# A change to a kernel

A Trainium2 kernel in raw Bass. Each change is traced through the code before it is run; then its result is given, and at the end why.

## The inputs

From the reference program:

~~~python
D_MODEL = 1024
BATCH = 1
SEQ = 512
DEPTH = 1
DEC_BATCH = 8
DEC_SEQ = 8
PAST_LEN = 4096
PAGE_SIZE = 128
ATT_HEADS = 4
ATT_HEAD_DIM = 64
ATT_V_DIM = 2 * ATT_HEAD_DIM
ATT_WIDTH = ATT_HEADS * ATT_V_DIM
SSD_HEADS = 8
SSD_HEAD_DIM = 64
SSD_WIDTH = SSD_HEADS * SSD_HEAD_DIM
SSD_GROUPS = 2
D_STATE = 128
CONV_W = 4
CONV_DIM = SSD_WIDTH + 2 * SSD_GROUPS * D_STATE
SSD_CHUNK = 128
MIX_WIDTH = ATT_WIDTH + SSD_WIDTH
IN_WIDTH = 3 * ATT_WIDTH + SSD_WIDTH + CONV_DIM + SSD_HEADS
SPLITS = [ATT_WIDTH, 2 * ATT_WIDTH, 3 * ATT_WIDTH, 3 * ATT_WIDTH + SSD_WIDTH,
          3 * ATT_WIDTH + SSD_WIDTH + CONV_DIM]
D_FF = 4 * D_MODEL
N_BUCKETS = 32
MAX_DISTANCE = 128
MAX_EXACT = N_BUCKETS // 2
Q_BLOCK = 128
EPS = 1e-6
kernel_name = "hymba_diffattn_ssd_decoder_step"
F32 = jnp.float32
~~~

The reference program's inputs, by name, type and shape:

~~~text
x_prompt: float32 [1, 512, 1024]
x_sample: float32 [8, 8, 1024]
cache_k: float32 [1, 320, 128, 4, 2, 64]
cache_v: float32 [1, 320, 128, 4, 128]
state_conv: float32 [1, 8, 3, 1024]
state_ssm: float32 [1, 8, 8, 64, 128]
page_table: int32 [8, 32]
c_prompt: float32 [1, 1024]
c_sample: float32 [8, 1024]
rel_bias: float32 [32, 4]
w_ada: float32 [1, 1024, 6144]
b_ada: float32 [1, 6144]
g_mix: float32 [1, 1024]
g_ffn: float32 [1, 1024]
w_in: float32 [1, 1024, 3080]
w_out: float32 [1, 1024, 1024]
lam_q1: float32 [1, 64]
lam_k1: float32 [1, 64]
lam_q2: float32 [1, 64]
lam_k2: float32 [1, 64]
subln_g: float32 [1, 128]
conv_w: float32 [1, 4, 1024]
conv_b: float32 [1, 1024]
dt_bias: float32 [1, 8]
a_log: float32 [1, 8]
d_skip: float32 [1, 8]
ssd_norm_g: float32 [1, 512]
w_up: float32 [1, 1024, 4096]
w_down: float32 [1, 4096, 1024]
g_final: float32 [1024]
~~~

## The kernel

This version passes the check below. Parts that the changes do not touch are left out, as marked.

~~~python
from contextlib import ExitStack
import concourse.bass as bass
from concourse import mybir
F32 = mybir.dt.float32
F32R = mybir.dt.float32r
I32 = mybir.dt.int32
ALU = mybir.AluOpType
ACT = mybir.ActivationFunctionType
AX = mybir.AxisListType.X
P = 128
D = 1024
KT = D // P
TP, NB, DT = 512, 8, 8
TS = NB * DT
T = TP + TS
HF = T // 2
MT = TP // P
PAGES, PAGE = 32, 128
H, HD, VD = 4, 64, 128
SH, SP_, NS, GR = 8, 64, 128, 2
# ... lines 21 to 28 left out
IP = 4
SLOTS = 4
SLOT = KT * IT
XPW = 3 + TP + NB * (DT + 3)
C_BADA, C_GMIX, C_GFFN, C_GFIN, C_CB, C_CW, C_SSD, C_SUB = 0, 48, 56, 64, 72, 80, 112, 116
NROW = 117
# ... lines 35 to 38 left out
class Tally:
    def __init__(self, sem):
        self.sem, self.n = sem, 0
    def up(self, ins):
        ins.then_inc(self.sem, 1)
        self.n = self.n + 1
def link(eng, ins, tally):
    tally.up(ins)
    eng.wait_ge(tally.sem, tally.n)
def program(nc, a, o, scratch):
    ctx = ExitStack()
    with ctx:
# ... lines 51 to 53 left out
        def S(name):
            if name not in sems:
                sems[name] = ctx.enter_context(nc.semaphore(name))
            return sems[name]
        SETUP_ACT = {"silu_exp": 1, "alog_exp": 2, "lam_exp": 3}
# ... lines 59 to 65 stand in the diff
            return sb(name, shape), rounded
        ring, ring_r = twin("ring", [P, SLOTS * SLOT])
        xT, xT_r = twin("xT", [P, KT, T])
        hT, hT_r = twin("hT", [P, KT, T])
        mix, mix_r = twin("mix", [P, KT, T])
        cst = sb("cst", [P, K_N])
        cols = sb("cols", [P, NROW])
        mod = sb("mod", [P, 48, 9])
        g1 = sb("g1", [P, KT, 9])
        g2 = sb("g2", [P, KT, 9])
        rs = sb("rs", [P, T])
        cT = sb("cT", [P, KT, 9])
        small = sb("small", [P, 64])
        rows = sb("rows", [P, 3, T])
        ptab = rows[32:33, :, :].rearrange("p r t -> p (r t)")[:, 0:NB * PAGES].bitcast(I32)
        tok = sb("tok", [P, 5, 3, SH])
        dec = sb("dec", [P, SH, MT + NB])
        arena, arena_r = twin("arena", [P, 27230])
        def at(off, *shape, parts=P, of=arena):
            n = 1
            for s in shape:
                n *= s
            v = of[0:parts, off:off + n]
            if len(shape) == 2:
                v = v.rearrange("p (a b) -> p a b", b=shape[1])
            if len(shape) == 3:
                v = v.rearrange("p (a b c) -> p a b c", b=shape[1], c=shape[2])
            if len(shape) == 4:
                v = v.rearrange("p (a b c d) -> p a b c d", b=shape[1], c=shape[2], d=shape[3])
            return v
        def at_r(off, *shape):
            return at(off, *shape, of=arena_r)
        kT = at(0, H, T)
        vtk = at(2304, 5, H * VD)
# ... lines 100 to 102 left out
        xp = at(8448, 8, XPW)
        qT = at(13272, H, TP)
        TMP = 15320
        xtok = at(TMP, 5, D)
# ... lines 107 to 126 left out
        xdt = at(TMP, 5, SH * SP_)
        xw = at(TMP + 2560, 5, SH * SP_)
# ... lines 129 to 136 stand in the diff
        xws = xw[0:TS, MT, :]
# ... lines 138 to 144 left out
        qcur = at(DEC + 13440, H, 32)
# ... lines 146 to 156 stand in the diff
        wdth, wdtl = at_r(TMP + 11440, KT, SH), at_r(TMP + 9856, KT, SH)
        mh, ml = hT_r, mix_r
        odt = at(14000, 2, H * TS)
        ytok = at(0, 2, D)
        ident = cst[:, K_ID:K_ID + P]
        ones = cst[:, K_ONE:K_ONE + P]
        bk = [ctx.enter_context(nc.psum_tensor(f"bank{i}", [P, 512], F32)) for i in range(8)]
        def ffn_banks(ph, c, t):
            b = 4 * ph if c is None else 4 * ((c + 1 + ph) % 2)
            return bk[b + 2 * t], bk[b + 2 * t + 1]
        n_in = 12
        N_ADA1, N_ADA2 = 8, 16
        I_IN = N_ADA1
# ... lines 170 to 175 left out
        I_LAST = I_LOOP + 16 * (NB - 1)
        I_OUT = I_LAST + 8
        I_UP = I_OUT + 4
# ... lines 179 to 193 left out
        def split_high(act, n, i=0, step=0):
            arrived(act, n, i, step)
            if n >= I_OUT + 2 or I_IN + 2 <= n < I_OUT:
                act.wait_ge(S("ring_used"), i * step + (n - 1))
            nc.scalar.activation(high(n), slot(n), ACT.Copy).then_inc(S("w_high"), 1)
        def split_low(v, n, i=0, step=0):
            v.wait_ge(S("w_high"), i * step + (split(n) + 1))
            nc.vector.tensor_tensor(slot_r(n), slot(n), high(n), ALU.subtract).then_inc(S("w_low"), 1)
# ... lines 202 to 325 left out
        by_dve = [sum(1 for kind, _ in tiles[:n] if kind not in "v") for n in range(len(tiles) + 1)]
# ... lines 327 to 330 left out
                tile_sign.append(("ring_used", I_IN + first[kind] + (t // 5 if kind == "v" else t // 2) + 1))
# ... lines 332 to 335 left out
        def _(pool):
# ... lines 337 to 362 left out
            pool.wait_ge(S("ssm_ready"), 1)
# ... lines 364 to 369 stand in the diff
            with pool.Fori(0, NB - 1) as i:
                pool.wait_ge(S("s_ps"), i * 8 + 8)
                pool.wait_ge(S("q_ready"), i + 1)
# ... lines 373 to 402 stand in the diff
# ... lines 403 to 421 left out
# ... lines 422 to 429 stand in the diff
# ... lines 430 to 450 left out
            def dense(bp, bs, w, c0, m, fs, hi, lo, start=True, stop=True):
                for j, f in enumerate(fs):
                    for k, (a_, b_) in enumerate(((w[0], hi), (w[0], lo), (w[1], hi))):
                        s = start and j == 0 and k == 0
                        e = stop and j == len(fs) - 1 and k == 2
                        mm(bp[0:m, 0:HF], a_[:, j, c0:c0 + m], b_[:, f, 0:HF], start=s, stop=e)
                        ins = mm(bs[0:m, 0:HF], a_[:, j, c0:c0 + m], b_[:, f, HF:T], start=s, stop=e)
                return ins
# ... lines 459 to 470 left out
            def conv_ends():
                pe.wait_ge(S("ends_ready"), 8)
                for c in range(8):
                    ins = tr(bk[c // 4][0:27, (c % 4) * P:(c % 4 + 1) * P], gc[:, c, :], ident)
# ... lines 475 to 485 stand in the diff
                    k = I_IN + first["v"] + half
# ... lines 487 to 506 left out
            pe.wait_ge(S("ip_act"), len(tiles))
# ... lines 508 to 609 left out
            def ssd_y(h):
                t, r = h // 2, h % 2
                pe.wait_ge(S("g_ready"), h + 1)
                if r == 0 and t >= 2:
                    pe.wait_ge(S("y_sb"), t - 1)
# ... lines 615 to 629 stand in the diff
                ins = tr(bk[3][:, t * P:(t + 1) * P], prev[:, MT - 1, t * P:(t + 1) * P], ident)
# ... lines 631 to 641 left out
# ... lines 642 to 650 stand in the diff
                    mm(bk[2 * g][:, 0:HF], ones, hT[:, t, 0:HF], start=(t % 2 == 0), stop=(t % 2 == 1))
# ... lines 652 to 664 left out
            def turn_k(n, g, i=None, step=0):
                arrived(pe, n, i, step) if step else arrived(pe, n)
                src = slot(n).rearrange("p (q c) -> p q c", q=IP)
# ... lines 668 to 704 left out
            def turn_p(g, exps):
                if g % 2 == 0 and g < 8:
                    pe.wait_ge(S("exp_done"), exps + (g // 2 + 1))
                bank = bk[4 + 2 * (g % 2)]
# ... lines 709 to 714 left out
            def combine(i, new):
                pe.wait_ge(S("on_ready"), i + 1)
                pe.wait_ge(S("new_sb"), new)
                mm(bk[7][:, P:P + NB * H], on, sel, start=True, stop=True).then_inc(S("od_ps"), 1)
            for g in range(8):
                turn_k(I_DEC + g, g)
                if g >= 1:
# ... lines 722 to 728 stand in the diff
# ... lines 729 to 745 left out
# ... lines 746 to 755 stand in the diff
                    x = 2 * k + t
                    if x >= 2:
                        pe.wait_ge(S("op_sb"), x - 1)
                    bp, bs = bk[2 * (x % 2)], bk[2 * (x % 2) + 1]
# ... lines 760 to 766 stand in the diff
                    pe.wait_ge(S("down_sb"), KT + 2)
                with pe.Fori(0, 2) as i:
                    for k in range(4):
                        w = parts(pe, up + k, i, 4)
                        for t in range(2):
# ... lines 772 to 779 stand in the diff
                        c, kk = k // 2, k % 2
                        pe.wait_ge(S("u_ready"), UH * ph + 8 * (kk + 1))
                        for t in range(2):
                            if kk == 0:
                                pe.wait_ge(S("down_sb"), i * 4 + (KT * ph + 2 * c + t + 1))
                            bp, bs = ffn_banks(ph, c, t)
                            ins = dense(bp, bs, w, t * P, P, range(8 * kk, 8 * kk + 8), uh, ul, kk == 0, kk == 1)
                            if t == 1:
                                ins.then_inc(S("ring_used"), 1)
# ... lines 789 to 799 stand in the diff
                        ins = tr(bk[w % 4][0:n, k * P:(k + 1) * P], hT[:, 4 * half + k, m * P:m * P + n], ident)
                    ins.then_inc(S("yt_ps"), 1)
        @block.scalar
        def _(act):
            step = Tally(S("act_step"))
            def A(out, in_, f, **kw):
                return act.activation(out, in_, f, **kw)
# ... lines 807 to 859 stand in the diff
                    ins = A(qT[:, t, 0:HF], bp[:, 0:HF], ACT.Copy, scale=HD ** -0.5)
                elif kind == "k":
                    ins = A(kT[:, t, 0:HF], bp[:, 0:HF], ACT.Copy)
                elif kind == "v":
                    half, m = t // 5, t % 5
# ... lines 865 to 875 left out
                if 1 <= n <= 8:
# ... lines 877 to 882 left out
                    w0, b0 = cols[:, C_CW + c:C_CW + c + 1], cols[:, C_CB + c:C_CB + c + 1]
# ... lines 884 to 893 left out
                if n == 11:
                    act.wait_ge(S("dt_gap"), 1)
                    A(rows[0:SH, 2, :], rows[0:SH, 2, :], ACT.Exp).then_inc(S("dt_w"), 1)
                    A(small[0:SH, 24:36], small[0:SH, 24:36], ACT.Exp).then_inc(S("dt_w"), 1)
                if 12 <= n <= 15:
                    act.wait_ge(S("ip_act"), 9 + n - 11)
                    act.wait_ge(S("ip_dve"), 9 + n - 11)
# ... lines 901 to 906 stand in the diff
                    for j in range(2):
# ... lines 908 to 910 left out
                        A(pj[:, x % 2, j, 0:nk], bk[2 + 2 * (x % 2) + j][:, 0:nk], ACT.Exp,
                          bias=small[:, 36 + 2 * (x % 2) + j:37 + 2 * (x % 2) + j],
                          accum_out=small[:, 40 + 2 * (x % 2) + j:41 + 2 * (x % 2) + j]).then_inc(S("att_exp"), 1)
                if x >= 1:
                    y = x - 1
                    act.wait_ge(S("att_t"), y + 1)
                    if y >= 2:
# ... lines 918 to 926 stand in the diff
                A(hT[:, 4 + h, 0:TP], hT[:, 4 + h, 0:TP], ACT.Exp, scale=-0.5).then_inc(S("att_r"), 1)
# ... lines 928 to 940 left out
            for b in range(NB):
                act.wait_ge(S("h0t_ps"), b + 1)
# ... lines 943 to 954 stand in the diff
                A(hT[:, t, :], mix[:, 4 + t, :], ACT.Square).then_inc(S("ssd_sq"), 1)
# ... lines 956 to 982 left out
            for page in range(PAGES):
                copy_page(page)
                if page % IP == IP - 1:
# ... lines 986 to 991 stand in the diff
# ... lines 992 to 1000 left out
            link(act, A(odt[:, 1, :], bk[4][:, 0:H * TS], ACT.Ln, scale=1.0 / VD, bias=cst_eps), step)
# ... lines 1002 to 1014 stand in the diff
                    act.wait_ge(S("up_ps"), i * 4 + (8 * ph + x // 2 + 1))
                else:
                    act.wait_ge(S("ring_used"), i * 4 + (n + 1))
# ... lines 1018 to 1030 left out
            for ph in range(2):
                up, down = I_UP + 16 * ph, I_UP + 16 * ph + 8
# ... lines 1033 to 1037 left out
                if ph == 0:
                    with act.Fori(0, 2) as i:
                        for k in range(4):
                            split_high(act, down + k + 2, i, 4)
# ... lines 1042 to 1049 stand in the diff
                    .then_inc(S("h_prompt"), 1)
# ... lines 1051 to 1057 left out
        def _(v):
            step = Tally(S("dve_step"))
            def L(ins):
                link(v, ins, step)
            def bc(ap, shape):
                return ap.to_broadcast(shape)
# ... lines 1064 to 1066 left out
            v.memset(small[:, 62:63], 0.0).then_inc(S("eps_ready"), 1)
# ... lines 1068 to 1073 stand in the diff
            v.tensor_tensor(ctmp[0:9, :], ctmp[0:9, :], crow[0:9, :], ALU.mult).then_inc(S("setup_dve"), 1)
            v.wait_ge(S("setup_act"), SETUP_ACT["alog_exp"])
# ... lines 1076 to 1089 stand in the diff
            L(v.tensor_copy(small[:, 20:24], bk[6][:, 4:8]))
            L(v.tensor_tensor(small[:, 17:18], small[:, 19:20], small[:, 18:19], ALU.subtract))
            v.tensor_scalar(small[:, 17:18], small[:, 17:18], -0.2, None, ALU.add).then_inc(S("setup_dve"), 1)
# ... lines 1093 to 1105 left out
            v.wait_ge(S("xt_a"), 5)
            v.memset(small[:, 61:62], 0.0).then_inc(S("x_free"), 1)
            def norm(k):
# ... lines 1109 to 1126 stand in the diff
            def gain(g, t0, c0):
# ... lines 1128 to 1130 left out
            def copy_ada(n0, iters):
                with v.Fori(0, iters) as i:
                    for q in range(2):
                        v.wait_ge(S("ring_used"), i * SLOTS + (n0 + 2 * q + 2))
                        v.tensor_copy(adas[:, q, :], bk[4 + q][:, :]).then_inc(S("ada_sb"), 1)
            copy_ada(0, N_ADA1 // SLOTS)
            v.wait_ge(S("mod_ps"), N_ADA1 // SLOTS)
# ... lines 1138 to 1153 stand in the diff
                step.up(v.tensor_copy(gc[:, c, 0:3], xp[:, c, TP:3 + TP]))
# ... lines 1155 to 1175 left out
            for n, (kind, t) in enumerate(tiles):
# ... lines 1177 to 1205 left out
                if kind == "v":
# ... lines 1207 to 1213 stand in the diff
                if kind == "q":
# ... lines 1215 to 1230 left out
            v.wait_ge(S("ip_act"), len(tiles))
# ... lines 1232 to 1281 left out
                v.tensor_copy(mix[:, h, 0:TP], bk[0][:, :]).then_inc(S("att_o"), 1)
            for x in range(NU + 3):
# ... lines 1284 to 1289 left out
                if x >= 2 and x % 2 == 0 and x <= NU:
                    v.wait_ge(S("ring_used"), I_ADA2 + x)
                    v.tensor_copy(adas2[:, x // 2 - 1, :], bk[1][:, :]).then_inc(S("ada_sb"), 1)
# ... lines 1293 to 1300 stand in the diff
            take_mod(bk[1], 16, 32)
            gain(g2, 32, C_GFFN).then_inc(S("mod2"), 1)
            v.wait_ge(S("mod2"), 1)
            v.wait_ge(S("xa_ready"), 8)
            for m in range(5):
                n = P if m < MT else TS
                v.wait_ge(S("xtk_ps"), m + 1)
                src = bk[m % 2][0:n, :].rearrange("p (h q) -> p h q", h=SH)
# ... lines 1309 to 1327 left out
            v.tensor_copy(rs[:, 0:512], bk[3][:, :]).then_inc(S("final_ready"), 1)
# ... lines 1329 to 1349 stand in the diff
                    v.wait_ge(S("y_ps"), 2 * t + 2)
# ... lines 1351 to 1391 left out
            def take_scores(g, n):
                v.wait_ge(S("s_ps"), n + (g + 1))
                bank, dst = bk[2 + g % 2], sc[:, g * 512:(g + 1) * 512]
                if g < 7:
                    chain.up(v.tensor_reduce(small[:, 36 + g:37 + g], bank[:, :], AX, ALU.max))
                    v.tensor_copy(dst, bank[:, :]).then_inc(S("s_sb"), 1)
                else:
                    chain.up(v.tensor_tensor(dst[:, 384:512], bank[:, 384:512], nearb[:, DT:NBIAS], ALU.add))
                    v.tensor_copy(dst[:, 0:384], bank[:, 0:384]).then_inc(S("s_sb"), 1)
                    v.wait_ge(S("s_sb"), n + 8)
                    v.wait_ge(chain.sem, chain.n)
                    link(v, v.tensor_reduce(small[:, 43:44], dst, AX, ALU.max), chain)
# ... lines 1404 to 1431 left out
            for g in range(8):
# ... lines 1433 to 1441 stand in the diff
# ... lines 1442 to 1468 left out
            v.memset(small[:, 61:62], 0.0).then_inc(S("od_ready"), 1)
# ... lines 1470 to 1484 stand in the diff
                if x % 2 == 0:
                    v.wait_ge(S("op_ps"), x // 2 + 1)
                else:
                    v.wait_ge(S("ring_used"), I_OUT + x // 2 + 1)
                bp, bs = bk[2 * (x % 2)], bk[2 * (x % 2) + 1]
# ... lines 1490 to 1497 left out
                v.tensor_tensor(xs, xs, g8, ALU.add).then_inc(S("op_sb"), 1)
# ... lines 1499 to 1508 stand in the diff
            square = Tally(S("square"))
            down_step = Tally(S("down_step"))
            def up_low(ph, x, i):
                v.wait_ge(S("u_high"), i * 8 + (UH * ph + x + 1))
# ... lines 1513 to 1537 left out
                    v.tensor_tensor(xs, xs, g8, ALU.add).then_inc(S("down_sb"), 1)
            for ph in range(2):
# ... lines 1540 to 1552 left out
                else:
                    for i in range(2):
                        for k in range(4):
                            if 4 * i + k < 6:
                                split_low(v, down + 4 * i + k + 2)
# ... lines 1558 to 1564 stand in the diff
# ... lines 1565 to 1567 left out
                v.tensor_copy(ytok[0:n, m % 2, TP:D], bk[(2 * m + 1) % 4][0:n, :]).then_inc(S("yt_v"), 1)
# ... lines 1569 to 1627 left out
~~~

## The check

Each version is built for the chip and then run in the instruction-level simulator with its race detector on. The run must end, and the outputs must be finite and agree with the reference within bounds. A version can fail by a data race, a semaphore race, a deadlock, NaN or inf, wrong values, a read of memory that it has not written, or a refusal by the build. The simulator fills memory that was never written with NaN and refuses most reads of bytes that still belong to an earlier tile.

## Change 1, to the kernel above

~~~diff
--- before.py
+++ after.py
@@ -59,7 +59,6 @@
         SETUP_DVE = {"silu_rows": 1, "lam_prod": 2, "ct_ready": 3, "lam_ready": 4, "tables_ready": 5, "prefix_ready": 6}
         SETUP_PS = {"cols_ps": 1, "ct_ps": 2, "lam_ps": 3, "tables_ps": 4, "cs_ps": 5}
         SSD_PS = {"tok_ps": 1, "dec_ps": 2, "final_ps": 3}
-        X_READY = {"x1_ready": 1, "x2_ready": 2}
         def twin(name, shape):
             with ExitStack() as place:
                 rounded = place.enter_context(nc.sbuf_tensor(name + "_r", shape, F32R))
@@ -129,8 +128,8 @@
         prev = at(TMP + 5120, 4, SH * SP_)
         btk = at(TMP + 7168, 5, GR * NS)
         cbT = at(TMP + 8448, GR, T)
-        lg = at(TMP + 9600, 2, T)
-        ceb = at(TMP + 10752, 2, T)
+        lg = at(13272, 3, T)
+        ceb = at(TMP + 9600, 3, T)
         h0 = xT[:, :, :].rearrange("p a b -> p (a b)")[:, 0:4096].rearrange("p (b t q) -> p b t q", b=NB, t=4)
         h0T = hT[:, :, :].rearrange("p a b -> p (a b)")[:, 0:4096].rearrange("p (b t q) -> p b t q", b=NB, t=4)
         bblk = at(TMP + 9600, GR, NB, NS)
@@ -146,11 +145,12 @@
         on = at(DEC + 13568, P)
         nearb = mod[:, 0:16, :].rearrange("p a b -> p (a b)")[:, 0:NBIAS]
         sel = g1[:, :, :].rearrange("p a b -> p (a b)")[:, 0:NB * H]
-        xtok2 = at(8192, 5, D)
+        xtok2 = [at(4864, 2, TP), at(4864 + D, 2, TP), kT[:, 0:2, 0:TP], kT[:, 2:4, 0:TP], vtk[:, 0:2, :]]
         UH = NF // 2
         u = at(0, UH, T)
         ul, uh = at_r(0, UH, T), at_r(UH * T, UH, T)
         hh_ffn = at_r(2 * UH * T, KT, T)
+        sq = at(2 * UH * T, KT, T)
         wh_ffn = at_r(2 * UH * T + KT * T, 2, SLOT)
         hh_in, hl = xT_r, hT_r
         wh_in = [at_r(TMP + 2048, SLOT), at_r(TMP + 7640, SLOT)]
@@ -364,6 +364,12 @@
             for b in range(NB):
                 pool.dma_start(o["ssm_s"][b * 512:(b + 1) * 512, :].rearrange("(t p) n -> p t n", p=P), h0[:, b, :, :])\
                     .then_inc(S("ssm_stored"), 16)
+            pool.wait_ge(S("dec_start_a"), 1)
+            for m in range(MT):
+                pool.dma_start(xtok2[m], a["x_prompt"][0, m * P:(m + 1) * P, :].rearrange("p (a c) -> p a c", a=2))\
+                    .then_inc(S("x_reloaded"), 16)
+            pool.dma_start(xtok2[MT][0:TS, :, :], a["x_sample"].rearrange("b t (a c) -> (b t) a c", a=2))\
+                .then_inc(S("x_reloaded"), 16)
             pool.wait_ge(S("dec_start"), 1)
             pool.tensor_copy(qcur[:, :, 0:2 * DT], qbd[:, 0, :, :, :].rearrange("p h j t -> p h (j t)"))\
                 .then_inc(S("q_ready"), 1)
@@ -373,30 +379,24 @@
                 pool.tensor_copy(qcur[:, :, 0:2 * DT],
                                  qbd[:, bass.ds(i + 1, 1), :, :, :].rearrange("p a h j t -> p (a h) (j t)"))\
                     .then_inc(S("q_ready"), 1)
-            pool.wait_ge(S("od_ready"), 1)
-            pool.wait_ge(S("ssm_stored"), 16 * NB)
-            for m in range(MT):
-                pool.dma_start(xtok2[:, m, :], a["x_prompt"][0, m * P:(m + 1) * P, :]).then_inc(S("x_reloaded"), 16)
-            pool.dma_start(xtok2[0:TS, MT, :], a["x_sample"].rearrange("b t d -> (b t) d")).then_inc(S("x_reloaded"), 16)
         @block.tensor
         def _(pe):
             mm, tr = pe.matmul, pe.transpose
-            def turn_x(k, src):
-                pe.wait_ge(S("x_reloaded" if k else "x_loaded"), 16 * 5)
-                for m in range(5):
-                    n = P if m < MT else TS
-                    for half in range(2):
-                        w = 2 * m + half
-                        if w >= 4:
-                            pe.wait_ge(S("xt_a" if half == 0 else "xt_v"), 5 * k + (w - 4) // 2 + 1)
-                        for f in range(4):
-                            ins = tr(bk[w % 4][:, f * P:f * P + n],
-                                     src[0:n, m, (4 * half + f) * P:(4 * half + f + 1) * P], ident[0:n, 0:n])
-                        ins.then_inc(S("xt_ps"), 1)
+            def turn_x(k, m, src, banks):
+                n = P if m < MT else TS
+                for half in range(2):
+                    if m >= len(banks) // 2 or k:
+                        pe.wait_ge(S("xt_a" if half == 0 else "xt_v"), 5 * k + m - len(banks) // 2 + 1)
+                    for f in range(4):
+                        ins = tr(banks[(2 * m + half) % len(banks)][:, f * P:f * P + n],
+                                 src[0:n, half, f * P:(f + 1) * P], ident[0:n, 0:n])
+                    ins.then_inc(S("xt_ps"), 1)
             pe.wait_ge(S("params_loaded"), 16 * N_PAR)
             pe.wait_ge(S("ada_sb"), 2)
             tr(bk[4][:, 0:NROW], vrow[0:NROW, :], ident[0:NROW, 0:NROW]).then_inc(S("setup_ps"), 1)
-            turn_x(0, xtok)
+            pe.wait_ge(S("x_loaded"), 16 * 5)
+            for m in range(5):
+                turn_x(0, m, xtok[:, m, :].rearrange("p (a c) -> p a c", a=2), bk[0:4])
             pe.wait_ge(S("setup_dve"), SETUP_DVE["silu_rows"])
             for k in range(KT):
                 ins = tr(bk[5][:, k * 9:(k + 1) * 9], ctmp[0:9, k * P:(k + 1) * P], ident[0:9, 0:9])
@@ -422,8 +422,9 @@
             def norm_sum(k):
                 for f in range(KT):
                     pe.wait_ge(S("squares"), KT * k + f + 1)
-                    mm(bk[6][:, 0:HF], ones, hT[:, f, 0:HF], start=(f == 0), stop=(f == KT - 1))
-                    ins = mm(bk[7][:, 0:HF], ones, hT[:, f, HF:T], start=(f == 0), stop=(f == KT - 1))
+                    x = hT if k == 0 else sq
+                    mm(bk[6][:, 0:HF], ones, x[:, f, 0:HF], start=(f == 0), stop=(f == KT - 1))
+                    ins = mm(bk[7][:, 0:HF], ones, x[:, f, HF:T], start=(f == 0), stop=(f == KT - 1))
                 ins.then_inc(S("ssum"), 1)
             def ada_parts(bank, j, w):
                 w = w.rearrange("p (k c) -> p k c", k=KT)
@@ -475,11 +476,10 @@
                 ins.then_inc(S("conv_ps"), 1)
                 pe.wait_ge(S("conv_rows"), 1)
             for n, (kind, t) in enumerate(tiles):
-                bp, bs = bk[2 * (n % 2)], bk[2 * (n % 2) + 1]
-                if n >= 2:
-                    pe.wait_ge(S("ip_act"), n - 1)
-                    if by_dve[n - 1] > 0:
-                        pe.wait_ge(S("ip_dve"), by_dve[n - 1])
+                bp, bs = bk[2 * (n % 4)], bk[2 * (n % 4) + 1]
+                if n >= 4:
+                    pe.wait_ge(S("ip_act"), n - 3)
+                    pe.wait_ge(S("ip_dve"), by_dve[n - 3])
                 sign = tile_sign[n][0]
                 if kind == "v":
                     half, m = t // 5, t % 5
@@ -615,15 +615,15 @@
                 y, ys = bk[4 + t % 2][64 * r:64 * r + 64, :], bk[6 + t % 2][64 * r:64 * r + 64, :]
                 hs = slice(h * SP_, (h + 1) * SP_)
                 for c in range(MT):
-                    mm(y[:, c * P:(c + 1) * P], xdt[:, c, hs], lg[:, h % 2, c * P:(c + 1) * P],
+                    mm(y[:, c * P:(c + 1) * P], xdt[:, c, hs], lg[:, h % 3, c * P:(c + 1) * P],
                        start=True, stop=(c == 0))
                     if c:
-                        mm(y[:, c * P:(c + 1) * P], prev[:, c - 1, hs], ceb[:, h % 2, c * P:(c + 1) * P],
+                        mm(y[:, c * P:(c + 1) * P], prev[:, c - 1, hs], ceb[:, h % 3, c * P:(c + 1) * P],
                            start=False, stop=True)
-                mm(ys[:, 0:TS], xdt[0:TS, MT, hs], lg[0:TS, h % 2, TP:T], start=True, stop=False)
+                mm(ys[:, 0:TS], xdt[0:TS, MT, hs], lg[0:TS, h % 3, TP:T], start=True, stop=False)
                 for b in range(NB):
                     ins = mm(ys[:, b * DT:(b + 1) * DT], h0T[:, b, t, 64 * r:64 * r + 64],
-                             ceb[:, h % 2, TP + b * DT:TP + (b + 1) * DT], start=False, stop=(b == NB - 1))
+                             ceb[:, h % 3, TP + b * DT:TP + (b + 1) * DT], start=False, stop=(b == NB - 1))
                 ins.then_inc(S("y_ps"), 1)
             pe.wait_ge(S("prev_done"), 1)
             for t in range(4):
@@ -642,9 +642,9 @@
             bcast(0)
             bcast(1)
             for h in range(SH):
-                ssd_y(h)
                 if h + 2 < SH:
                     bcast(h + 2)
+                ssd_y(h)
             for g in range(GR):
                 for t in (2 * g, 2 * g + 1):
                     pe.wait_ge(S("ssd_sq"), t + 1)
@@ -722,7 +722,13 @@
                     score(g - 1)
                 if g == 4:
                     new_scores()
+                if g >= 3:
+                    if g == 3:
+                        pe.wait_ge(S("x_reloaded"), 16 * 5)
+                    turn_x(1, g - 3, xtok2[g - 3], (bk[4], bk[6]))
             score(7)
+            pe.wait_ge(S("xt_a"), 10)
+            pe.wait_ge(S("xt_v"), 10)
             with pe.Fori(0, NB - 1) as i:
                 for what in STEPS:
                     kind, g = what[0], int(what[1:])
@@ -746,10 +752,7 @@
             combine(NB - 1, NB)
             pe.wait_ge(S("od_sq"), 1)
             mm(bk[4][:, 0:H * TS], ones, odt[:, 0, :], start=True, stop=True).then_inc(S("od_ss"), 1)
-            turn_x(1, xtok2)
             pe.wait_ge(S("mix_ready"), 2)
-            pe.wait_ge(S("xt_a"), 10)
-            pe.wait_ge(S("xt_v"), 10)
             for k in range(4):
                 w = parts(pe, I_OUT + k)
                 for t in range(2):
@@ -760,7 +763,6 @@
                     dense(bp, bs, w, t * P, P, range(KT), mh, ml)\
                         .then_inc(S("op_ps" if t == 0 else "ring_used"), 1)
             norm_sum(1)
-            pe.wait_ge(S("h_low"), 2 * KT)
             for ph in range(2):
                 up, down = I_UP + 16 * ph, I_UP + 16 * ph + 8
                 if ph == 1:
@@ -772,8 +774,14 @@
                             x = 2 * k + t
                             pe.wait_ge(S("up_sb"), i * 8 + (UH * ph + x + 1))
                             bp, bs = ffn_banks(ph, None, x % 2)
-                            dense(bp, bs, w, t * P, P, range(KT), hh_ffn, hl)\
-                                .then_inc(S("up_ps" if t == 0 else "ring_used"), 1)
+                            if ph == 0 and x == 0:
+                                for f in range(KT):
+                                    pe.wait_ge(S("h_low"), KT + f + 1)
+                                    ins = dense(bp, bs, [y[:, f:f + 1, :] for y in w], 0, P, (f,), hh_ffn, hl,
+                                                f == 0, f == KT - 1)
+                            else:
+                                ins = dense(bp, bs, w, t * P, P, range(KT), hh_ffn, hl)
+                            ins.then_inc(S("up_ps" if t == 0 else "ring_used"), 1)
                 with pe.Fori(0, 2) as i:
                     for k in range(4):
                         w = parts(pe, down + k, i, 4)
@@ -789,11 +797,12 @@
                             elif kk == 1:
                                 ins.then_inc(S("down_ps"), 1)
             norm_sum(2)
-            pe.wait_ge(S("h_prompt"), 3 * KT)
             for m in range(5):
                 n = P if m < MT else TS
                 for half in range(2):
                     w = 2 * m + half
+                    if m == 0:
+                        pe.wait_ge(S("h_prompt"), 2 * KT + 4 * (half + 1))
                     if w >= 4:
                         pe.wait_ge(S("yt_a" if half == 0 else "yt_v"), (w - 4) // 2 + 1)
                     for k in range(4):
@@ -807,53 +816,53 @@
             act.wait_ge(S("params_loaded"), 16 * N_PAR)
             A(ctmp[0:9, :], crow[0:9, :], ACT.Exp, scale=-1.0).then_inc(S("setup_act"), 1)
             A(small[0:SH, 16:17], small[0:SH, 5:6], ACT.Exp).then_inc(S("setup_act"), 1)
-            def take_x(k):
-                for m in range(5):
-                    n = P if m < MT else TS
-                    w = 2 * m
-                    act.wait_ge(S("xt_ps"), 10 * k + w + 1)
-                    A(xT[:, 0:4, m * P:m * P + n], bk[w % 4][:, :].rearrange("p (k c) -> p k c", k=4)[:, :, 0:n],
-                      ACT.Copy).then_inc(S("xt_a"), 1)
-            take_x(0)
+            def take_x(k, m, bank):
+                n = P if m < MT else TS
+                act.wait_ge(S("xt_ps"), 10 * k + 2 * m + 1)
+                A(xT[:, 0:4, m * P:m * P + n], bank[:, :].rearrange("p (k c) -> p k c", k=4)[:, :, 0:n],
+                  ACT.Copy).then_inc(S("xt_a"), 1)
+            for m in range(5):
+                take_x(0, m, bk[2 * (m % 2)])
             act.wait_ge(S("setup_ps"), SETUP_PS["lam_ps"])
             A(small[:, 18:20], bk[6][:, 0:2], ACT.Exp).then_inc(S("setup_act"), 1)
             act.wait_ge(S("xt_v"), 5)
             act.wait_ge(S("xt_a"), 5)
-            def norm(k):
-                for f in range(KT):
-                    A(hT[:, f, :], xT[:, f, :], ACT.Square).then_inc(S("squares"), 1)
+            def squares(k, f):
+                A(hT[:, f, :] if k == 0 else sq[:, f, :], xT[:, f, :], ACT.Square).then_inc(S("squares"), 1)
+            def rstd(k):
                 act.wait_ge(S("ssum"), k + 1)
                 link(act, A(rs[:, 0:HF], bk[6][:, 0:HF], ACT.Ln, scale=1.0 / D, bias=cst_eps), step)
                 link(act, A(rs[:, HF:T], bk[7][:, 0:HF], ACT.Ln, scale=1.0 / D, bias=cst_eps), step)
                 A(rs[:, :], rs[:, :], ACT.Exp, scale=-0.5).then_inc(S("rstd"), 1)
-            def modulate(k, g, sh):
-                for f in range(KT):
-                    act.wait_ge(S("xn"), KT * k + f + 1)
-                    A(hT[:, f, 0:TP], hT[:, f, 0:TP], ACT.Identity, scale=g[:, f, 0:1], bias=mod[:, sh + f, 0:1])\
-                        .then_inc(S("h_prompt"), 1)
+            def modulate(k, g, sh, hh):
+                for f in range(KT + 1):
+                    if f < KT:
+                        act.wait_ge(S("xn"), KT * k + f + 1)
+                        A(hT[:, f, 0:TP], hT[:, f, 0:TP], ACT.Identity, scale=g[:, f, 0:1], bias=mod[:, sh + f, 0:1])\
+                            .then_inc(S("h_prompt"), 1)
+                    if f >= 1:
+                        act.wait_ge(S("h_sample"), KT * k + f)
+                        act.wait_ge(S("h_prompt"), KT * k + f)
+                        A(hh[:, f - 1, :], hT[:, f - 1, :], ACT.Copy).then_inc(S("h_high"), 1)
             cst_eps = small[:, 63:64]
             act.wait_ge(S("eps_ready"), 1)
-            norm(0)
+            for f in range(KT):
+                squares(0, f)
+            rstd(0)
             act.wait_ge(S("x_free"), 1)
             act.wait_ge(S("tables_stored"), 16)
             act.wait_ge(S("wdt_loaded"), 16)
             A(wdth, wdt, ACT.Copy).then_inc(S("wdt_high"), 1)
             split_high(act, I_IN)
             split_high(act, I_IN + 1)
-            def high_parts(k, hh):
-                act.wait_ge(S("h_sample"), k + 1)
-                act.wait_ge(S("h_prompt"), KT * (k + 1))
-                for f in range(KT):
-                    A(hh[:, f, :], hT[:, f, :], ACT.Copy).then_inc(S("h_high"), 1)
             act.wait_ge(S("mod1"), 1)
-            modulate(0, g1, 0)
-            high_parts(0, hh_in)
+            modulate(0, g1, 0, hh_in)
             def sigmoid(out, x, done):
                 link(act, A(out, x, ACT.Exp, scale=-1.0), step)
                 link(act, A(out, out, ACT.Ln, bias=1.0), step)
                 A(out, out, ACT.Exp, scale=-1.0).then_inc(S(done), 1)
             for n, (kind, t) in enumerate(tiles):
-                bp = bk[2 * (n % 2)]
+                bp = bk[2 * (n % 4)]
                 sign, count = tile_sign[n]
                 act.wait_ge(S(sign), count)
                 if kind == "q":
@@ -901,6 +910,10 @@
                     sigmoid(mix[:, n - 8, :], zT[:, n - 12, :], "z_gate")
             NU = 16
             for x in range(NU + 1):
+                if x >= 7 and x % 4 == 3:
+                    h = x // 4 - 1
+                    act.wait_ge(S("att_o"), h + 1)
+                    A(hT[:, h, 0:TP], mix[:, h, 0:TP], ACT.Square).then_inc(S("att_sq"), 1)
                 if x < NU:
                     h, qb = x // MT, x % MT
                     nk = (qb + 1) * P
@@ -918,9 +931,8 @@
                         act.wait_ge(S("att_v"), y - 1)
                     nk = (y % MT + 1) * P
                     A(pts[:, y % 2, 0:nk], bk[6 + y % 2][:, 0:nk], ACT.Copy).then_inc(S("att_pt"), 1)
-            for h in range(H):
-                act.wait_ge(S("att_o"), h + 1)
-                A(hT[:, h, 0:TP], mix[:, h, 0:TP], ACT.Square).then_inc(S("att_sq"), 1)
+            act.wait_ge(S("att_o"), H)
+            A(hT[:, H - 1, 0:TP], mix[:, H - 1, 0:TP], ACT.Square).then_inc(S("att_sq"), 1)
             for h in range(H):
                 act.wait_ge(S("att_ss"), h + 1)
                 link(act, A(hT[:, 4 + h, 0:TP], bk[2 + h][:, :], ACT.Ln, scale=1.0 / VD, bias=cst_eps), step)
@@ -943,12 +955,12 @@
                 A(h0T[:, b, :, :].rearrange("p t q -> p (t q)"), bk[b % 2][:, :], ACT.Copy).then_inc(S("h0t_sb"), 1)
             for h in range(SH):
                 act.wait_ge(S("seg"), 5 * (h + 1))
-                if h >= 2:
-                    act.wait_ge(S("y_ps"), h - 1)
-                step.up(A(ceb[:, h % 2, 0:TP], bk[h % 2][:, :], ACT.Exp))
-                A(ceb[:, h % 2, TP:T], bk[2 + h % 2][:, 0:TS], ACT.Exp).then_inc(S("cexp"), 1)
-                step.up(A(lg[:, h % 2, 0:TP], lg[:, h % 2, 0:TP], ACT.Exp))
-                A(lg[0:TS, h % 2, TP:T], lg[0:TS, h % 2, TP:T], ACT.Exp).then_inc(S("lexp"), 1)
+                if h >= 3:
+                    act.wait_ge(S("y_ps"), h - 2)
+                step.up(A(ceb[:, h % 3, 0:TP], bk[h % 2][:, :], ACT.Exp))
+                A(ceb[:, h % 3, TP:T], bk[2 + h % 2][:, 0:TS], ACT.Exp).then_inc(S("cexp"), 1)
+                step.up(A(lg[:, h % 3, 0:TP], lg[:, h % 3, 0:TP], ACT.Exp))
+                A(lg[0:TS, h % 3, TP:T], lg[0:TS, h % 3, TP:T], ACT.Exp).then_inc(S("lexp"), 1)
             for t in range(4):
                 act.wait_ge(S("y_gated"), t + 1)
                 act.wait_ge(S("y_ps"), SH)
@@ -986,6 +998,10 @@
                     f = page // IP
                     A(mh[:, f, 0:TP if f < H else T], mix[:, f, 0:TP if f < H else T], ACT.Copy)\
                         .then_inc(S("m_high"), 1)
+                    if f >= 3:
+                        if f == 3:
+                            act.wait_ge(S("ssm_stored"), 16 * NB)
+                        take_x(1, f - 3, bk[4])
             with act.Fori(0, NB - 1) as i:
                 for page in range(PAGES):
                     copy_page(page, i)
@@ -1002,13 +1018,13 @@
             A(odt[:, 1, :], odt[:, 1, :], ACT.Exp, scale=-0.5).then_inc(S("od_r"), 1)
             act.wait_ge(S("mix_ready"), 1)
             A(mh[:, 0:H, TP:T], mix[:, 0:H, TP:T], ACT.Copy).then_inc(S("m_high"), 1)
-            take_x(1)
-            for k in range(4):
-                split_high(act, I_OUT + 2 + k)
-            act.wait_ge(S("x_ready"), X_READY["x1_ready"])
-            norm(1)
-            modulate(1, g2, 24)
-            high_parts(1, hh_ffn)
+            for f in range(KT):
+                act.wait_ge(S("op_sb"), f + 1)
+                squares(1, f)
+                if f % 2 == 1:
+                    split_high(act, I_OUT + 2 + f // 2)
+            rstd(1)
+            modulate(1, g2, 24, hh_ffn)
             def up_tile(ph, x, i):
                 n = I_UP + 16 * ph + x // 2
                 if x % 2 == 0:
@@ -1042,8 +1058,10 @@
                 else:
                     for k in range(6):
                         split_high(act, down + k + 2)
-            act.wait_ge(S("x_ready"), X_READY["x2_ready"])
-            norm(2)
+            for f in range(KT):
+                act.wait_ge(S("down_sb"), KT + 4 + f + 1)
+                squares(2, f)
+            rstd(2)
             for f in range(KT):
                 act.wait_ge(S("xn"), KT * 2 + f + 1)
                 A(hT[:, f, :], hT[:, f, :], ACT.Copy, scale=cols[:, C_GFIN + f:C_GFIN + f + 1])\
@@ -1068,6 +1086,7 @@
             v.wait_ge(S("params_loaded"), 16 * N_PAR)
             v.wait_ge(S("setup_ps"), SETUP_PS["cols_ps"])
             L(v.tensor_copy(cols[:, :], bk[4][:, 0:NROW]))
+            L(v.tensor_scalar(cols[:, C_SUB:C_SUB + 1], cols[:, C_SUB:C_SUB + 1], 0.8, None, ALU.mult))
             v.wait_ge(S("setup_act"), SETUP_ACT["silu_exp"])
             L(v.tensor_scalar(ctmp[0:9, :], ctmp[0:9, :], 1.0, None, ALU.add))
             L(v.reciprocal(ctmp[0:9, :], ctmp[0:9, :]))
@@ -1076,14 +1095,13 @@
             L(v.tensor_scalar(small[0:SH, 16:17], small[0:SH, 16:17], -1.0, None, ALU.mult))
             v.tensor_tensor(small[0:HD, 12:14], small[0:HD, 0:2], small[0:HD, 2:4], ALU.mult)\
                 .then_inc(S("setup_dve"), 1)
-            def take_x(k):
-                for m in range(5):
-                    n = P if m < MT else TS
-                    w = 2 * m + 1
-                    v.wait_ge(S("xt_ps"), 10 * k + w + 1)
-                    v.tensor_copy(xT[:, 4:8, m * P:m * P + n],
-                                  bk[w % 4][:, :].rearrange("p (k c) -> p k c", k=4)[:, :, 0:n]).then_inc(S("xt_v"), 1)
-            take_x(0)
+            def take_x(k, m, bank):
+                n = P if m < MT else TS
+                v.wait_ge(S("xt_ps"), 10 * k + 2 * m + 2)
+                v.tensor_copy(xT[:, 4:8, m * P:m * P + n], bank[:, :].rearrange("p (k c) -> p k c", k=4)[:, :, 0:n])\
+                    .then_inc(S("xt_v"), 1)
+            for m in range(5):
+                take_x(0, m, bk[2 * (m % 2) + 1])
             v.wait_ge(S("setup_ps"), SETUP_PS["ct_ps"])
             v.tensor_copy(cT[:, :, :], bk[5][:, 0:72].rearrange("p (k c) -> p k c", k=KT)).then_inc(S("setup_dve"), 1)
             v.wait_ge(S("setup_act"), SETUP_ACT["lam_exp"])
@@ -1109,18 +1127,27 @@
                 v.wait_ge(S("rstd"), k + 1)
                 for f in range(KT):
                     v.tensor_tensor(hT[:, f, :], xT[:, f, :], rs[:, :], ALU.mult).then_inc(S("xn"), 1)
-            def modulate(k, g, sh):
-                v.wait_ge(S("xn"), KT * (k + 1))
-                for f in range(KT):
-                    hs = hT[:, f, TP:T].rearrange("p (b t) -> p b t", b=NB)
-                    step.up(v.tensor_tensor(hs, hs, bc(g[:, f, 1:9].unsqueeze(2), [P, NB, DT]), ALU.mult))
-                v.wait_ge(step.sem, step.n)
-                for f in range(KT):
-                    hs = hT[:, f, TP:T].rearrange("p (b t) -> p b t", b=NB)
-                    ins = v.tensor_tensor(hs, hs, bc(mod[:, sh + f, 1:9].unsqueeze(2), [P, NB, DT]), ALU.add)
-                    if f < KT - 1:
-                        step.up(ins)
-                ins.then_inc(S("h_sample"), 1)
+            mod_step = Tally(S("mod_step"))
+            def modulate(k, g, sh, hh):
+                v.wait_ge(S("rstd"), k + 1)
+                for j in range(KT + 4):
+                    if j < KT:
+                        v.tensor_tensor(hT[:, j, :], xT[:, j, :], rs[:, :], ALU.mult).then_inc(S("xn"), 1)
+                    if 1 <= j <= KT:
+                        f = j - 1
+                        hs = hT[:, f, TP:T].rearrange("p (b t) -> p b t", b=NB)
+                        v.wait_ge(S("xn"), KT * k + f + 1)
+                        mod_step.up(v.tensor_tensor(hs, hs, bc(g[:, f, 1:9].unsqueeze(2), [P, NB, DT]), ALU.mult))
+                    if 2 <= j <= KT + 1:
+                        f = j - 2
+                        hs = hT[:, f, TP:T].rearrange("p (b t) -> p b t", b=NB)
+                        v.wait_ge(mod_step.sem, KT * k + f + 1)
+                        v.tensor_tensor(hs, hs, bc(mod[:, sh + f, 1:9].unsqueeze(2), [P, NB, DT]), ALU.add)\
+                            .then_inc(S("h_sample"), 1)
+                    if j >= 4:
+                        f = j - 4
+                        v.wait_ge(S("h_high"), KT * k + f + 1)
+                        v.tensor_tensor(hl[:, f, :], hT[:, f, :], hh[:, f, :], ALU.subtract).then_inc(S("h_low"), 1)
             def take_mod(bank, t0, nt):
                 L(v.tensor_tensor(mod[:, t0:t0 + nt, :], bank[:, 0:nt * 9].rearrange("p (t c) -> p t c", c=9),
                                   bc(cols[:, C_BADA + t0:C_BADA + t0 + nt].unsqueeze(2), [P, nt, 9]), ALU.add))
@@ -1138,16 +1165,10 @@
             take_mod(bk[3], 0, 16)
             gain(g1, 8, C_GMIX).then_inc(S("mod1"), 1)
             v.wait_ge(S("mod1"), 1)
-            norm(0)
-            modulate(0, g1, 0)
+            split_low(v, I_IN)
+            modulate(0, g1, 0, hh_in)
             v.wait_ge(S("wdt_high"), 1)
             v.tensor_tensor(wdtl, wdt, wdth, ALU.subtract).then_inc(S("wdt_low"), 1)
-            split_low(v, I_IN)
-            def low_parts(k, hh):
-                for f in range(KT):
-                    v.wait_ge(S("h_high"), KT * k + f + 1)
-                    v.tensor_tensor(hl[:, f, :], hT[:, f, :], hh[:, f, :], ALU.subtract).then_inc(S("h_low"), 1)
-            low_parts(0, hh_in)
             split_low(v, I_IN + 1)
             L(v.scalar_tensor_tensor(sel, picks[:, 1, :], small[:, 17:18], picks[:, 0, :], ALU.mult, ALU.add))
             def conv_taps(c):
@@ -1207,7 +1228,7 @@
                     if tile_sign[n][0] == "ring_used" and tile_sign[n][1] + 1 < I_IN + n_in:
                         split_low(v, tile_sign[n][1] + 1)
                     continue
-                bs = bk[2 * (n % 2) + 1]
+                bs = bk[2 * (n % 4) + 1]
                 sign, count = tile_sign[n]
                 v.wait_ge(S(sign), count)
                 sv = bs[:, TP - HF:HF].rearrange("p (b t) -> p b t", b=NB)
@@ -1293,8 +1314,8 @@
             v.wait_ge(S("att_o"), 4)
             for h in range(H):
                 v.wait_ge(S("att_r"), h + 1)
-                L(v.tensor_tensor(mix[:, h, 0:TP], mix[:, h, 0:TP], hT[:, 4 + h, 0:TP], ALU.mult))
-                v.tensor_scalar(mix[:, h, 0:TP], mix[:, h, 0:TP], cols[:, C_SUB:C_SUB + 1], 0.8, ALU.mult, ALU.mult)\
+                v.scalar_tensor_tensor(mix[:, h, 0:TP], mix[:, h, 0:TP], cols[:, C_SUB:C_SUB + 1], hT[:, 4 + h, 0:TP],
+                                       ALU.mult, ALU.mult)\
                     .then_inc(S("att_n"), 1)
             v.wait_ge(S("att_n"), H)
             v.wait_ge(S("mod_ps"), N_ADA1 // SLOTS + 1)
@@ -1329,21 +1350,21 @@
             for h in range(SH + 2):
                 if h < SH:
                     v.wait_ge(S("cs_bc"), h + 1)
-                    if h >= 2:
-                        v.wait_ge(S("y_ps"), h - 1)
+                    if h >= 3:
+                        v.wait_ge(S("y_ps"), h - 2)
                     for c in range(MT):
-                        v.scalar_tensor_tensor(lg[:, h % 2, c * P:(c + 1) * P], bk[h % 2][:, c * P:(c + 1) * P],
+                        v.scalar_tensor_tensor(lg[:, h % 3, c * P:(c + 1) * P], bk[h % 2][:, c * P:(c + 1) * P],
                                                tok[:, c, 1, h:h + 1], cst[:, K_NM:K_NM + P], ALU.subtract, ALU.add)\
                             .then_inc(S("seg"), 1)
-                    v.scalar_tensor_tensor(lg[0:TS, h % 2, TP:T], bk[2 + h % 2][0:TS, 0:TS], tok[0:TS, MT, 1, h:h + 1],
+                    v.scalar_tensor_tensor(lg[0:TS, h % 3, TP:T], bk[2 + h % 2][0:TS, 0:TS], tok[0:TS, MT, 1, h:h + 1],
                                            cst[0:TS, K_NMS:K_NMS + TS], ALU.subtract, ALU.add).then_inc(S("seg"), 1)
                 if 1 <= h <= SH:
                     k, g = h - 1, (h - 1) // 4
                     v.wait_ge(S("cb_sb"), 3)
                     v.wait_ge(S("lexp"), k + 1)
-                    step.up(v.tensor_tensor(lg[:, k % 2, 0:TP], lg[:, k % 2, 0:TP], cbT[:, g, 0:TP], ALU.mult))
-                    step.up(v.tensor_tensor(lg[0:TS, k % 2, TP:T], lg[0:TS, k % 2, TP:T], cbT[0:TS, g, TP:T], ALU.mult))
-                    v.tensor_tensor(ceb[:, k % 2, :], ceb[:, k % 2, :], xp[:, 6 + g, 0:T], ALU.mult)\
+                    step.up(v.tensor_tensor(lg[:, k % 3, 0:TP], lg[:, k % 3, 0:TP], cbT[:, g, 0:TP], ALU.mult))
+                    step.up(v.tensor_tensor(lg[0:TS, k % 3, TP:T], lg[0:TS, k % 3, TP:T], cbT[0:TS, g, TP:T], ALU.mult))
+                    v.tensor_tensor(ceb[:, k % 3, :], ceb[:, k % 3, :], xp[:, 6 + g, 0:T], ALU.mult)\
                         .then_inc(S("g_ready"), 1)
                 if h >= 2 and h % 2 == 1:
                     t = (h - 2) // 2
@@ -1433,9 +1454,15 @@
                 v.wait_ge(S("m_high"), g + 1)
                 end = TP if g < H else T
                 step.up(v.tensor_tensor(ml[:, g, 0:end], mix[:, g, 0:end], mh[:, g, 0:end], ALU.subtract))
-                take_scores(g, 0)
-                if g == 3:
+                if g >= 1:
+                    take_scores(g - 1, 0)
+                if g == 4:
                     take_new(0, 0)
+                if g >= 3:
+                    if g == 3:
+                        v.wait_ge(S("ssm_stored"), 16 * NB)
+                    take_x(1, g - 3, bk[6])
+            take_scores(7, 0)
             largest(0)
             v.memset(small[:, 61:62], 0.0).then_inc(S("od_sb"), 1)
             v.wait_ge(S("od_sb"), 1)
@@ -1470,15 +1497,14 @@
             v.wait_ge(S("ssm_stored"), 16 * NB)
             v.wait_ge(S("od_r"), 1)
             r4 = odt[:, 1, :].rearrange("p (h t) -> p h t", h=H)
-            L(v.tensor_tensor(mix[:, 0:H, TP:T], mix[:, 0:H, TP:T], r4, ALU.mult))
-            v.tensor_scalar(mix[:, 0:H, TP:T], mix[:, 0:H, TP:T], cols[:, C_SUB:C_SUB + 1], 0.8, ALU.mult, ALU.mult)\
+            v.scalar_tensor_tensor(mix[:, 0:H, TP:T], mix[:, 0:H, TP:T], cols[:, C_SUB:C_SUB + 1], r4,
+                                   ALU.mult, ALU.mult)\
                 .then_inc(S("mix_ready"), 1)
             split_low(v, I_OUT)
             split_low(v, I_OUT + 1)
             v.wait_ge(S("m_high"), KT + 1)
             v.tensor_tensor(ml[:, 0:H, TP:T], mix[:, 0:H, TP:T], mh[:, 0:H, TP:T], ALU.subtract)\
                 .then_inc(S("mix_ready"), 1)
-            take_x(1)
             v.wait_ge(S("xt_a"), 10)
             v.wait_ge(S("xt_v"), 10)
             for x in range(KT):
@@ -1499,10 +1525,7 @@
                 v.wait_ge(S("op_sb"), x + 1)
                 if x % 2 == 1:
                     split_low(v, I_OUT + 2 + x // 2)
-            v.memset(small[:, 61:62], 0.0).then_inc(S("x_ready"), 1)
-            norm(1)
-            modulate(1, g2, 24)
-            low_parts(1, hh_ffn)
+            modulate(1, g2, 24, hh_ffn)
             for k in range(4):
                 v.memset(small[:, 61:62], 0.0).then_inc(S("down_sb"), 1)
                 v.wait_ge(S("down_sb"), k + 1)
@@ -1558,7 +1581,6 @@
                             if k % 2 == 1:
                                 down_tiles(ph, k // 2, i)
             v.wait_ge(S("down_sb"), 2 * KT + 4)
-            v.memset(small[:, 61:62], 0.0).then_inc(S("x_ready"), 1)
             norm(2)
             for m in range(5):
                 n = P if m < MT else TS
~~~

### Trace

1. Hunks in order.
- X_READY is dropped.
- `lg` becomes 3 x T at 13272; `ceb` becomes 3 x T at TMP+9600.
- `xtok2` becomes five views; `sq` is new at 2*UH*T.
- Pool: the x reload moves ahead of decode, behind `dec_start_a`.
- PE: `turn_x` works per m; `norm_sum` reads `sq` for k>0; projection tiles rotate over 8 banks; SSD uses h%3 and `bcast` goes before `ssd_y`; x is turned in the first decode pass through bk[4], bk[6]; the first up tile waits `h_low` per f; the last transposes wait `h_prompt` per half.
- ACT: `take_x` per m; `squares`/`rstd` split; `modulate` merged with the high parts; attention squares interleaved; `squares(1,f)` behind `op_sb`, `squares(2,f)` behind `down_sb`.
- DVE: C_SUB prescaled by 0.8; `modulate` pipelined with `mod_step`; `take_scores` shifted by one; `x_ready` increments removed.

2. Space. T=576, TMP=15320. `lg` covers 13272..15000, below TMP and inside the old qT (13272..15320). `ceb` covers 24920..26648 of 27230. UH=16, so `sq` covers 18432..23040, the bytes of `hh_ffn`. All are inside the arena. Buffers declared in left-out lines cannot be compared.

3. Three-deep SSD. Head 3 writes slot 0 after `y_ps` >= 1 on both ACT and DVE, which is head 0 done. Head 7 waits 5, which is head 4 done, slot 1. Correct. `bcast(h+2)` now precedes the `g_ready` wait; its own waits are in left-out lines, so this stays open.

4. x at start. With four banks, m=2 waits `xt_a` >= 5*0+2-2+1 = 1, the old count. ACT takes bk[2*(m%2)] and DVE the next bank. Same mapping.

5. x in decode. With two banks, m=0 waits `xt_a` and `xt_v` >= 5, m=4 waits 9. ACT waits `xt_ps` >= 10+2m+1 and DVE 10+2m+2. Can the three engines block each other?
- PE at g=3 runs turn_k(3), score(2), turn_x(0).
- DVE at g=3 waits `m_high` 4, takes scores 2, then x 0.
- ACT raises `m_high` to 4 before its take.
- PE at g=4 needs `xt_a` 6 and `xt_v` 6, both reached by those takes.
- PE ends with turn_x(4), score(7); DVE takes x 4, then scores 7.
No cycle appears. h0 lies in xT, and both takers wait `ssm_stored` 16*NB first. Later use of bk[4], bk[6] is held by `xt_a` 10 and `xt_v` 10. The reload keeps kT columns TP..T and vtk block 4. The increment of `dec_start_a` is in no printed line; left out, not guessed.

6. Pipelined modulate, k=0. DVE j=0 raises xn to 1; j=1 waits 1 and multiplies; j=2 waits `mod_step` 1 and adds, `h_sample` 1; j=4 waits `h_high` 1. ACT's copy 0 needs `h_prompt` 1, `h_sample` 1, and before it xn 2, issued at j=1. The last, j=11, waits `h_high` 8; ACT's f=8 pass needs `h_sample` 8 from j=9. No block. `hh_in` overwrites xT[f] only after xn f+1, through `h_prompt`. For k=1 the offsets are 8. `split_low(I_IN)` ahead of it needs `w_high` 1, which ACT produces before its `mod1` wait. Closed.

7. Tiles over 8 banks. Tile n reuses the banks of n-4 and waits `ip_act` n-3 and by_dve[n-3]; at n=4 that covers tile 0. Tiles 2 and 3 first touch bk[4..7]; the DVE ada copies and ACT `rstd` reads precede `h_high`/`h_low`. `conv_ends` writes bk[0], bk[1], but its call site is left out.

8. Attention squares. ACT at x=7 waits `att_o` 1, whose unit 3 got its `pts` copy at x=4; x=11 and x=15 follow, and head 3 comes after the loop. C_SUB: (mix*0.8w)*r equals the old product; the prescale is linked.

9. norm 1. `squares(1,f)` waits `op_sb` f+1. It writes `sq`, not hT, which `mh` still occupies for the out projection. PE's `norm_sum(1)` writes bk[6], bk[7] after the out projection, whose tiles use bk[2*(x%2)] and the next, so 0..3. The last tiles may still be draining there, yet no bank is shared. `modulate(1)` waits rstd 2, after all eight sums. `hh_ffn` over `sq` is also behind `ssum` 2. Clean.

10. norm 2. The same early start is used here; are its banks free? Before, ACT waited `x_ready` 2, which DVE raised only after `v.wait_ge(S("down_sb"), 2 * KT + 4)`, i.e. 20. Now ACT waits `down_sb` >= KT+4+f+1, so 13 for f=0, and raises squares to 17. PE reaches `norm_sum(2)` right after the down loops, and its first wait is squares >= 17.

11. Banks of the last down tiles: ph=1, `b = 4 * ((c + 1 + ph) % 2)`. c=0 gives 0 and c=1 gives 4. In trip i=1, c=1, t=0 (f=6) uses bk[4], bk[5]; t=1 (f=7) uses bk[6], bk[7]. `norm_sum(2)` begins with `mm(bk[6][:, 0:HF], ..., start=(f == 0))`, then bk[7]. Those banks hold f=7's down result until DVE adds it into xT.

12. Does any other wait cover the drain of f=7? PE's last `down_sb` wait is at kk=0, i=1, c=1, t=1: 4+8+2+1+1 = 16, meaning only f=0..3 of this phase are drained. `ins.then_inc(S("down_ps"), 1)` is a signal, not a wait. Squares 17 requires only 13. The waits for squares 18..24 stand behind the first pair of matmuls, so they come too late. ACT's last weight split waits for earlier ring uses, not for DVE. DVE's wait for 20 guards its own `norm(2)` only.

13. So PE can write bk[6]/bk[7] while, or before, DVE reads tile 7. In-order PE issue puts the write after PE's own down matmuls and says nothing about DVE. The Trainium skill's PSUM page says a TensorE write and a VectorE access of one bank and quadrant at once raise a collision, and that such access must be guarded by semaphore. Here f=0's squares are normally ready long before the last down matmul ends, so the overlap is the expected schedule.

14. Remaining: final transposes wait `h_prompt` 20 and 24, matching halves of rows 0..3 and 4..7. The first up tile accumulates f by f with start on f=0 and stop on f=7, and `h_low` 9..16 matches. Both hold.

15. Weighing: the open points (`dec_start_a`, `bcast`, `conv_ends`) rest on unseen lines. The one fault that printed lines prove is `norm_sum(2)` overwriting bk[6], bk[7] before DVE drains the last down tile, once the `x_ready` barrier is gone. The race detector should report this unordered pair before any output comparison; wrong values would follow otherwise.

Verdict before the run: it fails with a data race (chance of passing: 4 in 100).

### Result

The version failed with a data race.

~~~text
PsumBankConflict: PSUM bank conflict (core 0): DVE READ(bank6) and the earlier PE WRITE(bank6) both use PSUM bank 6, partitions 0-31, and nothing orders them: the earlier instruction is PE instruction #8137 and engine DVE is only synchronized with PE instructions through #8136.
Prior Instruction I-7826 :  PE Matmult wait:S[squares]>=17 out=[dt.float32@bank6_set:[[512, 128], [1, 288]]] in=[dt.float32@arena_set+18432:[[27230, 128], [1, 288]], dt.float32@cst_set+128:[[465, 128], [1, 128]]] start_tensor_calc=True stop_tensor_calc=False tile_size=(128, 128) tile_position=(0, 0) 
Current Instruction I-11472 : DVE TensorScalarPtr wait:S[ring_used]>=200 out=[dt.float32@xT_set+4032:[[4608, 128], [1, 288]]] in=[dt.float32@bank6_set:[[512, 128], [1, 288]], dt.float32@mod_set+423:[[432, 128], [1, 1]], dt.float32@xT_set+4032:[[4608, 128], [1, 288]]] op0=AluOpType.mult reverse0=False op1=AluOpType.add reverse1=False apply_transpose=False is_tensor_scalar_addr=False is_scalar_tensor_tensor=True is_tensor_tensor_scan=False negate_second_output=False  update:S[down_step]++1
~~~

## Trying a fix

Steps 10 to 13 found this. `PE Matmult wait:S[squares]>=17` is the first matmul of `norm_sum(2)`, into bank6; the DVE read updates `xT_set+4032`, which is 7 * 576, the tile f=7. PE must wait for `down_sb` 20, as the dropped `x_ready` chain once ensured.

~~~diff
--- before.py
+++ after.py
@@ -797,4 +797,5 @@
                             elif kk == 1:
                                 ins.then_inc(S("down_ps"), 1)
+            pe.wait_ge(S("down_sb"), 2 * KT + 4)
             norm_sum(2)
             for m in range(5):
~~~

DVE makes four setup increments and eight per phase, so 20 means that f=7 has left bk[6] and bk[7]. DVE needs only down matmuls that PE issued before the wait, so no cycle arises, and ACT may still square tiles early. The wait also orders the final transposes after every down drain. The remaining risk is a later fault in the per-half `h_prompt` waits or in the outputs, which the stopped run had not reached. Chance of passing: 88 in 100.

The patched version passed the check.

The pass confirms that 20 suffices and closes no cycle. The patch cures the fault: the first pair overwrites f=7's banks, so no smaller count would do there. It gives up `norm_sum(2)` running beside the last drains; the early squares stay. "DVE needs only down matmuls" leans on the left-out lines of DVE's down tiles. The pass is the simulator's; the patched version was not run on a chip. No hunk was tested alone.

## Why change 1 failed

The deciding rule is in the Trainium skill's PSUM page: accesses by two engines to one bank and quadrant must be guarded by semaphore.

Before the change, ACT waited for `x_ready` 2, raised after `down_sb` reached 2*8+4 = 20, so every drain preceded the squares, and with them PE's sums.

A chip would be harmed too: a collision if the accesses overlap, and by the code f=7's sums lost if PE writes first (not run).

The trace in hindsight. The verdict was right, by the real cause; steps 10 to 13 decided it and hold. Step 3 (`bcast`), step 5 (`dec_start_a`) and step 7 (`conv_ends`) left doubts on left-out lines; step 6 took `w_high` 1 though `split` is left out. The patched version's pass settles these for the simulator, since the patch leaves them alone. Step 13's "normally ready long before" was a guess at timing that the verdict did not need.

To carry over. When one wait for a whole stage is split into waits per tile, list the PSUM banks that the next stage's writes reuse, and check that a wait, or a chain of waits through other engines, orders the last drain of each such bank before the first write into it.
